# A change to a kernel

A Trainium2 kernel in Tile. Each change is traced through the code before it is run; then its result is given, and at the end why.

## The inputs

From the reference program:

~~~python
D_MODEL = 1024
BATCH = 1
SEQ = 512
DEPTH = 2
HEAD_DIM = 64
ROPE_THETA = 10000.0
NORM_EPS = 1e-6
BLOCK = 128
A_HEADS = 6
IDX_HEADS = 8
IDX_DIM = 64
TOPK_MAX = 256
B_GROUPS = ((128, 1), (512, 4), (2048, 16))
B_HEADS_PER_GROUP = 4
B_HEADS = B_HEADS_PER_GROUP * len(B_GROUPS)
C_HEADS = 8
C_KV_HEADS = 2
C_WINDOW = 128
N_BRANCHES = 3
D_FF = 4 * D_MODEL
IN_WIDTHS = (A_HEADS * HEAD_DIM, HEAD_DIM, HEAD_DIM,
             IDX_HEADS * IDX_DIM, IDX_DIM, IDX_HEADS,
             B_HEADS * HEAD_DIM, B_HEADS * HEAD_DIM, B_HEADS * HEAD_DIM,
             C_HEADS * HEAD_DIM, C_KV_HEADS * HEAD_DIM, C_KV_HEADS * HEAD_DIM,
             N_BRANCHES * D_MODEL)
IN_WIDTH = sum(IN_WIDTHS)
kernel_name = "hybrid_gated_dsa_dilated_sinkswa"
_drawn_inputs = setup_inputs
def setup_inputs(seed: int = 0) -> dict:
    key = jax.random.key(seed)
    ks = jax.random.split(key, 15)
    def normal(k, shape, scale):
        return jax.random.normal(k, shape, jnp.float32) * scale
    def gain(k, shape):
        return 1.0 + 0.05 * jax.random.normal(k, shape, jnp.float32)
    x = normal(ks[0], (BATCH, SEQ, D_MODEL), 1.0)
    positions = jnp.tile(jnp.arange(SEQ, dtype=jnp.int32)[None, :], (BATCH, 1))
    return {
        "x": x,
        "positions": positions,
        "attn_norm": gain(ks[1], (DEPTH, D_MODEL)),
        "w_in": normal(ks[2], (DEPTH, D_MODEL, IN_WIDTH), D_MODEL ** -0.5),
        "idx_k_norm": gain(ks[3], (DEPTH, IDX_DIM)),
        "sinks": normal(ks[4], (DEPTH, C_HEADS), 0.5),
        "w_a": normal(ks[5], (DEPTH, A_HEADS * HEAD_DIM, D_MODEL), (A_HEADS * HEAD_DIM) ** -0.5),
        "w_b": normal(ks[6], (DEPTH, B_HEADS_PER_GROUP * HEAD_DIM, D_MODEL), (B_HEADS_PER_GROUP * HEAD_DIM) ** -0.5),
        "w_c": normal(ks[7], (DEPTH, C_HEADS * HEAD_DIM, D_MODEL), (C_HEADS * HEAD_DIM) ** -0.5),
        "w_o": normal(ks[8], (DEPTH, D_MODEL, D_MODEL), D_MODEL ** -0.5),
        "mlp_norm": gain(ks[9], (DEPTH, D_MODEL)),
        "w_up": normal(ks[10], (DEPTH, D_MODEL, D_FF), D_MODEL ** -0.5),
        "w_down": normal(ks[11], (DEPTH, D_FF, D_MODEL), D_FF ** -0.5),
        "final_norm": gain(ks[12], (D_MODEL,)),
    }
def setup_inputs(seed=0):
    import zlib
    import numpy as np
    out = dict(_drawn_inputs(seed))
    spreads = {}
    factors = {'idx_k_norm': 3.559, 'sinks': 8.0}
    for name, (base, spread) in spreads.items():
        noise = np.random.default_rng([zlib.crc32(name.encode()), seed]).standard_normal(out[name].shape)
        drawn = base * np.exp(spread * noise) if base else spread * noise
        out[name] = __import__('jax').numpy.asarray(drawn.astype(out[name].dtype))
    for name, factor in factors.items():
        out[name] = (out[name] * factor).astype(out[name].dtype)
    return out
~~~

## The kernel

This version passes the check below.

~~~python
import math
from fractions import Fraction
from contextlib import ExitStack
from itertools import chain
import numpy as np
import concourse.bacc as _bacc
import concourse.bass as bass
import concourse.tile as tile
from concourse import mybir
from concourse._compat import with_exitstack
from concourse.bass_utils import run_bass_kernel_spmd
from concourse.masks import make_identity
F32 = mybir.dt.float32
F32R = mybir.dt.float32r
BF16 = mybir.dt.bfloat16
I32 = mybir.dt.int32
AF = mybir.ActivationFunctionType
ALU = mybir.AluOpType
P = 128
T = 512
NT = 4
D = 1024
NK = 8
HD = 64
DEPTH = 2
EPS = 1e-6
NEG = -1.0e30
TAKEN = -3.0e38
TOPK = 128
SC = 0.125
OFF_A, OFF_IQ, OFF_IK = 0, 512, 1024
OFF_BQ, OFF_BK, OFF_BV = 1096, 1864, 2632
OFF_CQ, OFF_CK = 3400, 3912
OFF_G = 4168
def f32(ap):
    return ap.bitcast(F32)
class Trunk:
    def __init__(self, ctx, tc, ins, out, dbg=None):
        self.tc, self.nc, self.ins, self.out = tc, tc.nc, ins, out
        self.dbg = dbg or {}
        pool = lambda n, **kw: ctx.enter_context(tc.tile_pool(name=n, **kw))
        self.cp = pool("cp", bufs=1)
        self.sb = pool("sb", bufs=2)
        self.ps = pool("ps", bufs=2, space=bass.MemoryType.PSUM)
        self.dr = pool("dr", bufs=1, space=bass.MemoryType.DRAM)
        self.n = 0
        self.late = []
    def uid(self, s):
        self.n += 1
        return f"{s}_{self.n}"
    BUFS = dict(a=15, raw=4, hi=5, lo=5, t=6, sg=4, pt=3, lg=3, st=24, mb=3)
    def st(self, shape, tag, dt=F32, bufs=None):
        return self.sb.tile(shape, dt, tag=tag, name=self.uid(tag), bufs=bufs or self.BUFS[tag])
    def arena(self, shape, dt=F32R):
        return self.st(shape, "a", dt)
    def psum(self, shape, tag):
        return self.ps.tile(shape, F32, tag=tag, name=self.uid("ps" + tag),
                            bufs=dict(g=3, l=2, t=2, o=1)[tag])
    def dump(self, name, ap):
        if name in self.dbg:
            self.nc.sync.dma_start(self.dbg[name], ap)
    def make_ident(self):
        self.ident = self.cp.tile([P, P], F32, name="ident")
        make_identity(self.nc, self.ident)
    def norm_consts(self):
        self.mhalf = self.cp.tile([P, 1], F32, name="mhalf")
        self.nc.gpsimd.memset(self.mhalf, -0.5)
    def masks(self):
        nc, cp = self.nc, self.cp
        w = self.st([P, 4, P], "t")
        nc.gpsimd.memset(w, 0.0)
        le, gt, ge, d16 = (w[:, i, :] for i in range(4))
        tri = lambda o, pat, cm, base: nc.gpsimd.affine_select(
            out=o, in_=o, pattern=[[pat, P]], compare_op=ALU.is_ge, fill=NEG,
            base=base, channel_multiplier=cm)
        tri(le, -1, 1, 0)
        tri(gt, 1, -1, -1)
        tri(ge, 1, -1, 0)
        it = self.st([P, P], "t", I32)
        nc.gpsimd.iota(it, pattern=[[-1, P]], base=P, channel_multiplier=1)
        nc.vector.tensor_scalar(it, it, 3, None, op0=ALU.bitwise_and)
        nc.vector.tensor_copy(d16, it)
        nc.vector.tensor_scalar(d16, d16, 0.5, NEG, op0=ALU.is_gt, op1=ALU.mult)
        tri(d16, -1, 1, 0)
        self.m_le = cp.tile([P, P], BF16, name="m_le")
        nc.vector.tensor_copy(self.m_le, le)
        self.m_c = cp.tile([P, 2, P], BF16, name="m_c")
        self.m_b0 = cp.tile([P, 2, P], BF16, name="m_b0")
        self.m_b1 = cp.tile([P, 2, P], BF16, name="m_b1")
        for m, x, y in ((self.m_c, gt, le), (self.m_b0, ge, le), (self.m_b1, le, d16)):
            nc.vector.tensor_copy(m[:, 0, :], x)
            nc.vector.tensor_copy(m[:, 1, :], y)
        sel = cp.tile([4, 2, P], F32, name="sel")
        nc.gpsimd.memset(sel, 1.0)
        for pr in range(2):
            s2 = sel[:, pr, :]
            nc.gpsimd.affine_select(out=s2, in_=s2, pattern=[[1, P]], compare_op=ALU.is_ge,
                                    fill=0.0, base=pr * P, channel_multiplier=-64)
            nc.gpsimd.affine_select(out=s2, in_=s2, pattern=[[-1, P]], compare_op=ALU.is_ge,
                                    fill=0.0, base=63 - pr * P, channel_multiplier=64)
        self.sel = cp.tile([4, 2, P], F32R, name="selr")
        nc.vector.tensor_copy(self.sel, sel)
    def load_positions(self):
        pos = self.cp.tile([P, NT], I32, name="pos")
        self.nc.sync.dma_start(pos, self.ins["positions"].rearrange("o (b p) -> p (o b)", p=P))
        return pos
    def inverse_freqs(self):
        inv = self.cp.tile([P, 32], F32, name="inv")
        vals = (10000.0 ** (-np.arange(32) / 32)).astype(np.float32)
        for i in range(32):
            self.nc.gpsimd.memset(inv[:, i : i + 1], float(vals[i]))
        return inv
    def rope_turns(self, pos, inv):
        v = self.nc.vector
        n = NT * 32
        keep = lambda dt=F32: self.arena([P, n], dt)
        posf = self.cp.tile([P, NT], F32, name="posf")
        yield v.tensor_copy(posf, pos)
        ang = keep()
        yield v.tensor_tensor(
            ang.rearrange("p (b d) -> p b d", d=32), inv.unsqueeze(1).to_broadcast([P, NT, 32]),
            posf.unsqueeze(2).to_broadcast([P, NT, 32]), op=ALU.mult)
        whole = keep(I32)
        yield v.tensor_copy(whole, ang)
        parts = self.arena([P, 4, n], I32)
        yield v.tensor_scalar(parts[:, 0, :], whole, 255, None, op0=ALU.bitwise_and)
        for j in (1, 2):
            yield v.tensor_scalar(parts[:, j, :], whole, 8 * j, 255, op0=ALU.arith_shift_right, op1=ALU.bitwise_and)
        yield v.tensor_scalar(parts[:, 3, :], whole, 24, None, op0=ALU.arith_shift_right)
        pf = self.arena([P, 4, n], F32)
        yield v.tensor_copy(pf, parts)
        wf = keep()
        yield v.tensor_copy(wf, whole)
        s1, s2 = keep(), keep()
        yield v.tensor_tensor(s2, ang, wf, op=ALU.subtract)
        yield v.tensor_scalar(s2, s2, float(np.float32(1 / (2 * math.pi))), None, op0=ALU.mult)
        inv2pi = Fraction(INV_2PI_NUM, 1 << 160)
        for j in range(4):
            c = (inv2pi * (1 << (8 * j))) % 1
            c1 = Fraction(round(c * (1 << 14)), 1 << 14)
            p = pf[:, j, :]
            if j == 0:
                yield v.tensor_scalar(s1, p, float(c1), None, op0=ALU.mult)
            else:
                yield v.scalar_tensor_tensor(s1, p, float(c1), s1, op0=ALU.mult, op1=ALU.add)
            yield v.scalar_tensor_tensor(s2, p, float(np.float32(float(c - c1))), s2, op0=ALU.mult, op1=ALU.add)
        near = keep()
        def wrap(x):
            yield v.tensor_scalar(near, x, ROUND, ROUND, op0=ALU.add, op1=ALU.subtract)
            yield v.tensor_tensor(x, x, near, op=ALU.subtract)
        yield from wrap(s1)
        yield v.tensor_tensor(s1, s1, s2, op=ALU.add)
        yield from wrap(s1)
        q = keep()
        yield v.tensor_scalar(near, s1, 0.25, None, op0=ALU.is_gt)
        yield v.scalar_tensor_tensor(q, s1, 0.25, near, op0=ALU.add, op1=ALU.subtract)
        self.turns = (s1, q)
    def rope_sines(self, s1, s2):
        nc, cp = self.nc, self.cp
        self.cos = cp.tile([P, NT, 64], F32, name="cos")
        self.sin = cp.tile([P, NT, 64], F32, name="sin")
        two_pi = float(np.nextafter(np.float32(2 * math.pi), np.float32(0)))
        s1v, s2v = (s.rearrange("p (b d) -> p b d", d=32) for s in (s1, s2))
        nc.scalar.activation(self.sin[:, :, 32:64], s1v, AF.Sin, scale=two_pi)
        nc.scalar.activation(self.sin[:, :, 0:32], s1v, AF.Sin, scale=-two_pi)
        for h in range(2):
            nc.scalar.activation(self.cos[:, :, h * 32 : h * 32 + 32], s2v, AF.Sin, scale=two_pi)
    def square_sum(self, h, half):
        nc = self.nc
        ss = self.st([P, 1], "st")
        junk = self.st([P, T], "sg")
        nc.scalar.activation(junk, h[:, half * T : half * T + T], AF.Square, accum_out=ss)
        if half == 0:
            nc.vector.tensor_scalar(ss, ss, D * EPS, None, op0=ALU.add)
        return ss
    def norm(self, h, gb, ss0=None):
        nc = self.nc
        ss0 = ss0 if ss0 is not None else self.square_sum(h, 0)
        ss1 = self.square_sum(h, 1)
        ms = self.st([P, 1], "st")
        nc.vector.tensor_scalar(ms, ss1, ss0, 1.0 / D, op0=ALU.add, op1=ALU.mult)
        rs = self.st([P, 1], "st")
        nc.gpsimd.tensor_tensor(rs, ms, self.mhalf, op=ALU.pow)
        yield
        for half in range(2):
            u = self.st([P, T], "t")
            s = slice(half * T, half * T + T)
            nc.vector.scalar_tensor_tensor(u, h[:, s], rs, gb[:, s], op0=ALU.mult, op1=ALU.mult)
            yield u
    def gain(self, ap):
        gb = self.arena([P, D], F32)
        self.nc.sync.dma_start(gb, ap.partition_broadcast(P))
        return gb
    def norm_T_steps(self, h, gb, tb, uT, ss0=None, late=False):
        nc = self.nc
        halves = self.norm(h, gb, ss0)
        next(halves)
        yield
        if late:
            halves = list(halves)
            yield
        pss = [self.transposes(u, 4) for u in halves]
        yield
        for half, ps in enumerate(pss):
            hi = uT["hi"][:, half * 4 : half * 4 + 4, tb * P : (tb + 1) * P]
            lo = uT["lo"][:, half * 4 : half * 4 + 4, tb * P : (tb + 1) * P]
            nc.scalar.copy(hi, ps)
            nc.vector.tensor_tensor(lo, ps, f32(hi), op=ALU.subtract)
        yield
    def norm_T(self, *args):
        g = self.norm_T_steps(*args, late=True)
        next(g)
        next(g)
        self.late.append(g)
    def catch_up(self):
        for g in self.late:
            run(g)
        self.late = []
    def load(self, parts, width, lo_eng=None):
        nc = self.nc
        raw = self.st([P, 1024], "raw")
        for dst, src in parts:
            nc.sync.dma_start(dst(raw), src)
        hi = self.st([P, 1024], "hi", F32R)
        lo = self.st([P, 1024], "lo", F32R)
        nc.scalar.copy(hi[:, :width], raw[:, :width])
        (lo_eng or nc.vector).tensor_tensor(lo[:, :width], raw[:, :width], f32(hi[:, :width]), op=ALU.subtract)
        return hi, lo
    def load_chunk(self, w, k0, nk, cols, pool_tiles=()):
        n = sum(c for _, c in cols)
        out = []
        for k in range(k0, k0 + nk, 2):
            parts = []
            off = 0
            for c0, c in cols:
                def dst(raw, off=off, c=c):
                    return raw[:, : 2 * n].rearrange("p (k n) -> p k n", k=2)[:, :, off : off + c]
                parts.append((dst, w[k * P : (k + 2) * P, c0 : c0 + c].rearrange("(k p) n -> p k n", p=P)))
                off += c
            hi, lo = self.load(parts, 2 * n, self.nc.gpsimd if (k - k0) // 2 in pool_tiles else None)
            for i in range(2):
                out.append((hi[:, i * n : (i + 1) * n], lo[:, i * n : (i + 1) * n]))
        return out
    def mm3(self, out, lhs, rhs, start, stop):
        nc = self.nc
        (lh, ll), (rh, rl) = lhs, rhs
        nc.tensor.matmul(out, lh, rh, start=start, stop=False)
        nc.tensor.matmul(out, lh, rl, start=False, stop=False)
        nc.tensor.matmul(out, ll, rh, start=False, stop=stop)
    def gemm_tok(self, uT, w, cols, tbs, evac, wk=None, pool_tiles=(3,)):
        n = sum(c for _, c in cols)
        wk = wk or self.load_chunk(w, 0, NK, cols, pool_tiles)
        post = None
        for tb in tbs:
            ps = self.psum([P, T], "g")
            for k in range(NK):
                lhs = tuple(uT[x][:, k, tb * P : (tb + 1) * P] for x in ("hi", "lo"))
                self.mm3(ps[:, :n], lhs, wk[k], k == 0, k == NK - 1)
            self.catch_up()
            nxt = evac(tb, ps)
            if post is not None:
                post()
            post = nxt
            yield
        if post is not None:
            post()
            yield
    def rope(self, src, tb, nh, dup=1):
        nc = self.nc
        x = src.rearrange("p (h two d) -> p h two d", two=2, d=32)
        c = self.cos[:, tb : tb + 1, :].to_broadcast([P, nh, 64])
        s = self.sin[:, tb : tb + 1, :].rearrange("p o (two d) -> p o two d", two=2).to_broadcast([P, nh, 2, 32])
        t1 = self.st([P, T], "t")
        t2 = self.st([P, T], "t")
        v1 = t1[:, : nh * 64].rearrange("p (h d) -> p h d", d=64)
        v2 = t2[:, : nh * 64].rearrange("p (h two d) -> p h two d", two=2, d=32)
        nc.vector.tensor_tensor(v1, src.rearrange("p (h d) -> p h d", d=64), c, op=ALU.mult)
        nc.vector.tensor_tensor(v2, x[:, :, ::-1, :], s, op=ALU.mult)
        v2 = t2[:, : nh * 64].rearrange("p (h d) -> p h d", d=64)
        if dup == 1:
            self.last_dve = nc.vector.tensor_tensor(v1, v1, v2, op=ALU.add)
            return t1
        o = self.st([P, T], "t")
        ov = o[:, : nh * dup * 64].rearrange("p (h e d) -> p h e d", e=dup, d=64)
        nc.vector.tensor_tensor(
            ov, v1.unsqueeze(2).to_broadcast([P, nh, dup, 64]),
            v2.unsqueeze(2).to_broadcast([P, nh, dup, 64]), op=ALU.add)
        return o
    def transposes(self, src, n):
        ps = self.psum([P, 4, P], "t")
        for i in range(n):
            self.nc.tensor.transpose(ps[:, i, :], src[:, i * P : (i + 1) * P], self.ident)
        return ps
    def stack_q(self, roped, nh):
        nc = self.nc
        q = self.arena([P, 8, P])[:, :nh, :]
        np_ = nh // 2
        ps = self.transposes(roped, np_)
        for e in range(2):
            src = ps[e * 64 : e * 64 + 64, :np_, :]
            hi = q[0:64, e::2, :]
            nc.scalar.copy(hi, src)
            nc.vector.tensor_tensor(q[64:128, e::2, :], src, f32(hi), op=ALU.subtract)
        return q
    def dup_k(self, roped, n, tb, dst):
        nc = self.nc
        ps = self.transposes(roped, n)
        for i in range(n):
            hi = dst[i][:, 0, tb * P : (tb + 1) * P]
            nc.scalar.copy(hi, ps[:, i, :])
            nc.vector.tensor_tensor(dst[i][:, 1, tb * P : (tb + 1) * P], ps[:, i, :], f32(hi), op=ALU.subtract)
    def stack_v(self, src, dst):
        nc = self.nc
        nc.scalar.copy(dst[:, 0:64], src)
        nc.vector.tensor_tensor(dst[:, 64:128], src, f32(dst[:, 0:64]), op=ALU.subtract)
    def qk(self, out, q, k, c0, n):
        nc = self.nc
        nc.tensor.matmul(out, q, k[:, 0, c0 : c0 + n], start=True, stop=False)
        nc.tensor.matmul(out, q, k[:, 1, c0 : c0 + n], start=False, stop=True)
    def softmax(self, ps_list, masks, n, init=None, sink=None, normalize=True):
        nc = self.nc
        nh = len(ps_list)
        lg = self.st([P, 1024], "lg")
        nm = self.st([P, 4], "st")
        den = self.st([P, 4], "st")
        for i, ps in enumerate(ps_list):
            li = lg[:, i * n : (i + 1) * n]
            self.last_dve = nc.vector.tensor_tensor_reduce(
                out=li, in0=ps, in1=masks[i], scale=-SC, scalar=init[i] if init else 3.0e38,
                op0=ALU.add, op1=ALU.min, accum_out=nm[:, i : i + 1])
        for i in range(nh):
            li = lg[:, i * n : (i + 1) * n]
            nc.scalar.activation(li, li, AF.Exp, bias=nm[:, i : i + 1], scale=-1.0, accum_out=den[:, i : i + 1])
        if sink is not None:
            es = self.st([P, 4], "st")
            nc.vector.tensor_tensor(es[:, :nh], sink, nm[:, :nh], op=ALU.add)
            nc.scalar.activation(es[:, :nh], es[:, :nh], AF.Exp)
            nc.vector.tensor_tensor(den[:, :nh], den[:, :nh], es[:, :nh], op=ALU.add)
        if normalize:
            rd = self.st([P, 4], "st")
            nc.vector.reciprocal(rd[:, :nh], den[:, :nh])
            for i in range(nh):
                li = lg[:, i * n : (i + 1) * n]
                if i % 2:
                    nc.scalar.mul(li, li, rd[:, i : i + 1])
                else:
                    nc.vector.tensor_scalar(li, li, rd[:, i : i + 1], None, op0=ALU.mult)
        return lg, nm, den
    def split_pt(self, ps, n):
        nc = self.nc
        pt = self.st([P, 2, T], "pt", F32R)
        nc.scalar.copy(pt[:, 0, :n], ps)
        self.last_dve = nc.vector.tensor_tensor(pt[:, 1, :n], ps, f32(pt[:, 0, :n]), op=ALU.subtract)
        return pt
    def av_shared(self, pts, vs, n):
        nc = self.nc
        ps = self.psum([P, T], "o")
        for i, (pt, v) in enumerate(zip(pts, vs)):
            nc.tensor.matmul(ps[:, :n], v, pt[:, 0, :n], start=i == 0, stop=False)
            nc.tensor.matmul(ps[:, :n], v, pt[:, 1, :n], start=False, stop=i == len(pts) - 1)
        return ps
    def put_o(self, ps, heads, qb, oT):
        nc = self.nc
        n = len(heads) * P
        t = self.st([P, T], "t")
        nc.scalar.copy(t[0:64, :n], ps[64:128, :n])
        for i, hd in enumerate(heads):
            o = oT(hd // 2)[(hd % 2) * 64 : (hd % 2) * 64 + 64, qb * P : (qb + 1) * P]
            nc.vector.tensor_tensor(o, ps[0:64, i * P : (i + 1) * P], t[0:64, i * P : (i + 1) * P], op=ALU.add)
    def idx_project(self, uT, w, wk=None):
        self.iq = {}
        def ev(tb, ps):
            r = self.rope(ps, tb, 8)
            def post():
                self.iq[tb] = self.stack_q(r, 8)
            return post
        yield from self.gemm_tok(uT, w, [(OFF_IQ, 512)], range(1, NT), ev, wk)
    def small_project(self, uT, w, l):
        nc = self.nc
        self.ikd = self.arena([P, 2, T])
        self.ckd = [self.arena([P, 2, T]) for _ in range(2)]
        self.cv = self.arena([P, NT, 2, P])
        self.iw = {}
        def ev(tb, ps):
            sq = self.st([P, 64], "st64", bufs=4)
            ss = self.st([P, 1], "st")
            nc.scalar.activation(sq, ps[:, 0:64], AF.Square, accum_out=ss)
            ms = self.st([P, 1], "st")
            nc.vector.tensor_scalar(ms, ss, 1.0 / HD, EPS, op0=ALU.mult, op1=ALU.add)
            rs = self.st([P, 1], "st")
            nc.gpsimd.tensor_tensor(rs, ms, self.mhalf, op=ALU.pow)
            ikn = self.st([P, 64], "st64", bufs=4)
            nc.vector.scalar_tensor_tensor(ikn, ps[:, 0:64], rs, self.ikg[l], op0=ALU.mult, op1=ALU.mult)
            iw = self.st([P, 8], "iw", bufs=8)
            nc.vector.tensor_scalar(iw, ps[:, 64:72], float(np.float32(8 ** -0.5)), None, op0=ALU.mult)
            self.iw[tb] = iw
            ck = self.rope(ps[:, 72:200], tb, 2, dup=2)
            for g in range(2):
                self.stack_v(ps[:, 200 + 64 * g : 264 + 64 * g], self.cv[:, tb, g, :])
            ik = self.rope(ikn, tb, 1, dup=2)
            def post():
                self.dup_k(ck, 2, tb, self.ckd)
                self.dup_k(ik, 1, tb, [self.ikd])
            return post
        yield from self.gemm_tok(uT, w, [(OFF_IK, 72), (OFF_CK, 256)], (1, 2, 3, 0), ev)
    def idx_score(self):
        nc = self.nc
        self.score = {}
        a2, a1 = self.arena([P, D], F32), self.arena([P, D], F32)
        accs = {3: a2[:, 0:T], 2: a1[:, 0:T], 1: a2[:, T:D]}
        for qb in (3, 2, 1):
            n = (qb + 1) * P
            acc = accs[qb]
            for h in range(8):
                ps = self.psum([P, T], "l")
                self.qk(ps[:, :n], self.iq[qb][:, h, :], self.ikd, 0, n)
                rel = self.st([P, T], "t")
                nc.scalar.activation(rel[:, :n], ps[:, :n], AF.Relu, scale=SC)
                wcol = self.iw[qb][:, h : h + 1]
                if h == 0:
                    nc.vector.tensor_scalar(acc[:, :n], rel[:, :n], wcol, None, op0=ALU.mult)
                else:
                    nc.vector.scalar_tensor_tensor(acc[:, :n], rel[:, :n], wcol, acc[:, :n], op0=ALU.mult, op1=ALU.add)
                yield
            dg = acc[:, qb * P : n]
            nc.vector.tensor_tensor(dg, dg, self.m_le, op=ALU.add)
            self.score[qb] = acc
            self.dump(f"score{qb}", acc)
            yield
    def topk(self):
        nc = self.nc
        self.mask_a = {0: self.m_le}
        for qb in (1, 2, 3):
            n = (qb + 1) * P
            acc = self.score[qb]
            for r in range(TOPK // 8):
                m8 = self.st([P, 8], "m8", bufs=4)
                with self.tc.issue_after(self.last_dve.ins):
                    nc.vector.max(out=m8, in_=acc[:, :n])
                    nc.vector.match_replace(out=acc[:, :n], in_to_replace=m8, in_values=acc[:, :n], imm_value=TAKEN)
                yield
            mb = self.st([P, T], "mb", BF16)
            nc.vector.tensor_scalar(mb[:, :n], acc[:, :n], -2.0e38, NEG, op0=ALU.is_gt, op1=ALU.mult)
            self.mask_a[qb] = mb
            yield
    def a_project(self, uT, w):
        self.aq = {}
        self.akd = self.arena([P, 2, T])
        self.av = self.arena([P, NT, P])
        def ev(tb, ps):
            self.stack_v(ps[:, 448:512], self.av[:, tb, :])
            r = self.rope(ps[:, :448], tb, 7)
            k2 = self.st([P, T], "t")
            self.nc.vector.tensor_copy(
                k2[:, :P].rearrange("p (e d) -> p e d", e=2),
                r[:, 384:448].unsqueeze(1).to_broadcast([P, 2, 64]))
            def post():
                self.dup_k(k2, 1, tb, [self.akd])
                self.aq[tb] = self.stack_q(r, 6)
            return post
        yield from self.gemm_tok(uT, w, [(OFF_A, 512)], range(NT), ev)
    def a_attend(self):
        nc = self.nc
        self.oA = [self.arena([P, 2, T], F32), self.arena([P, 2, T], F32)]
        oT = lambda p: self.oA[p // 2][:, p % 2, :]
        def unit(qb, h0):
            n = (qb + 1) * P
            lgs, pts = [], []
            def logits():
                for hs in ((h0, h0 + 1), (h0 + 2,)):
                    pss = []
                    for h in hs:
                        ps = self.psum([P, T], "l")
                        self.qk(ps[:, :n], self.aq[qb][:, h, :], self.akd, 0, n)
                        pss.append(ps[:, :n])
                    lg, _, _ = self.softmax(pss, [self.mask_a[qb][:, :n]] * len(hs), n)
                    lgs.extend(lg[:, i * n : (i + 1) * n] for i in range(len(hs)))
            def transpose():
                for sb in range(qb + 1):
                    ps = self.psum([P, 4, P], "t")
                    for i in range(3):
                        nc.tensor.transpose(ps[:, i, :], lgs[i][:, sb * P : (sb + 1) * P], self.ident)
                    pts.append(self.split_pt(ps.rearrange("p h q -> p (h q)")[:, : 3 * P], 3 * P))
            def values():
                ps = self.av_shared(pts, [self.av[:, sb, :] for sb in range(qb + 1)], 3 * P)
                self.put_o(ps, [h0, h0 + 1, h0 + 2], qb, oT)
            return logits, transpose, values
        yield from pipeline([unit(qb, h0) for qb in range(NT) for h0 in (0, 3)])
    def c_project(self, uT, w):
        self.cq = {}
        def ev(tb, ps):
            r = self.rope(ps, tb, 8)
            def post():
                self.cq[tb] = self.stack_q(r, 8)
            return post
        yield from self.gemm_tok(uT, w, [(OFF_CQ, 512)], range(NT), ev)
    def c_attend(self, l):
        nc = self.nc
        nc.gpsimd.tensor_scalar(self.nsink[l], self.sink[l], -1.0, None, op0=ALU.mult)
        self.oC = [self.arena([P, 2, T], F32), self.arena([P, 2, T], F32)]
        oT = lambda p: self.oC[p // 2][:, p % 2, :]
        def unit(qb, g):
            b0 = max(qb - 1, 0)
            nb = qb - b0 + 1
            n = nb * P
            mask = self.m_c.rearrange("p b c -> p (b c)")[:, 2 * P - n :]
            lgs, pts = [], []
            def logits():
                pss = []
                for i in range(4):
                    if i % 2 == 0:
                        ps = self.psum([P, T], "l")
                    o = ps[:, (i % 2) * 256 : (i % 2) * 256 + n]
                    self.qk(o, self.cq[qb][:, 4 * g + i, :], self.ckd[g], b0 * P, n)
                    pss.append(o)
                lg, _, _ = self.softmax(
                    pss, [mask] * 4, n,
                    init=[self.nsink[l][:, 4 * g + i : 4 * g + i + 1] for i in range(4)],
                    sink=self.sink[l][:, 4 * g : 4 * g + 4])
                lgs.append(lg)
            def transpose():
                for sb in range(nb):
                    ps = self.psum([P, 4, P], "t")
                    for i in range(4):
                        nc.tensor.transpose(ps[:, i, :], lgs[0][:, i * n + sb * P : i * n + (sb + 1) * P], self.ident)
                    pts.append(self.split_pt(ps.rearrange("p h q -> p (h q)"), T))
            def values():
                ps = self.av_shared(pts, [self.cv[:, b0 + sb, g, :] for sb in range(nb)], T)
                self.put_o(ps, [4 * g + i for i in range(4)], qb, oT)
            return logits, transpose, values
        yield from pipeline([unit(qb, g) for qb in range(NT) for g in range(2)])
    def b_alloc(self):
        self.stat_n = self.st([P, 2, NT, 4], "bst", bufs=6)
        self.stat_c = self.st([P, 2, NT, 4], "bst", bufs=6)
    def b_project(self, uT, w, pr):
        nc = self.nc
        res = {}
        for which, off in (("v", OFF_BV), ("q", OFF_BQ), ("k", OFF_BK)):
            cols = [(off + g * 256 + pr * P, P) for g in range(3)]
            if which != "v":
                dst = [self.arena([P, 2, T]) for _ in range(3)]
                res[which] = dst
                def ev(tb, ps, dst=dst):
                    r = self.rope(ps[:, :384], tb, 6)
                    def post():
                        pt = self.transposes(r, 3)
                        s = slice(tb * P, (tb + 1) * P)
                        nc.scalar.copy(dst[0][:, 0, s], pt[:, 0, :])
                        nc.vector.tensor_tensor(dst[0][:, 1, s], pt[:, 0, :], f32(dst[0][:, 0, s]), op=ALU.subtract)
                        for g in (1, 2):
                            src = pt[:, g, :].rearrange("p (j r) -> p r j", r=4)
                            hi, lo = (dst[g][:, x, :].rearrange("p (r j) -> p r j", r=4)[:, :, tb * 32 : tb * 32 + 32]
                                      for x in (0, 1))
                            nc.scalar.copy(hi, src)
                            nc.vector.tensor_tensor(lo, src, f32(hi), op=ALU.subtract)
                    return post
            else:
                v0 = self.arena([P, 2, NT, P])
                raw = self.arena([P, NT, 256], F32)
                res["v0"] = v0
                def ev(tb, ps, v0=v0, raw=raw):
                    nc.scalar.copy(v0[:, 0, tb, :], ps[:, 0:P])
                    nc.vector.tensor_tensor(v0[:, 1, tb, :], ps[:, 0:P], f32(v0[:, 0, tb, :]), op=ALU.subtract)
                    t = self.st([P, T], "t")
                    nc.scalar.copy(t[:, :256], ps[:, P:384])
                    nc.sync.dma_start(raw[tb * 32 : tb * 32 + 32, :, :], t[:, :256])
            yield from self.gemm_tok(uT, w, cols, range(NT), ev)
            if which == "v":
                vh = self.arena([P, NT, 256])
                vl = self.arena([P, NT, 256])
                nc.scalar.copy(vh, raw)
                nc.vector.tensor_tensor(vl, raw, f32(vh), op=ALU.subtract)
                res["v1"] = (vh, vl)
        self.b[pr] = res
    def b_attend(self, pr):
        nc = self.nc
        r = self.b[pr]
        ob = self.arena([P, 2, T], F32)
        o0, o1 = ob[:, 0, :], ob[:, 1, :]
        self.ob[pr] = (o0, o1)
        def unit(e, kind, b2, po):
            j = 2 * pr + e
            ep = slice(e * 64, e * 64 + 64)
            q = lambda g, s: tuple(r["q"][g][ep, x, s] for x in (0, 1))
            k = lambda g, s: tuple(r["k"][g][ep, x, s] for x in (0, 1))
            st = self.stat_n if kind == 0 else self.stat_c
            bs = (2 * b2, 2 * b2 + 1)
            nbs = [min(b, 1) + 1 if kind == 0 else 2 for b in bs]
            blocks = [(i, x) for i in range(2) for x in range(nbs[i])]
            tiles = {}
            def logits():
                pss, masks = [], []
                ps = self.psum([P, T], "l")
                for i, b in enumerate(bs):
                    s = slice(b * P, (b + 1) * P)
                    n = nbs[i] * P
                    o = ps[:, i * 256 : i * 256 + n]
                    if kind == 0:
                        self.mm3(o, q(0, s), k(0, slice((b + 1) * P - n, (b + 1) * P)), True, True)
                    else:
                        for g in (1, 2):
                            self.mm3(o[:, (g - 1) * P : g * P], q(g, s), k(g, s), True, True)
                    m = self.m_b0 if kind == 0 else self.m_b1
                    pss.append(o)
                    masks.append(m.rearrange("p b c -> p (b c)")[:, 256 - n :])
                lg = tiles["lg"] = self.st([P, 1024], "lg")
                for i, b in enumerate(bs):
                    self.last_dve = nc.vector.tensor_tensor_reduce(
                        out=lg[:, i * 256 : i * 256 + nbs[i] * P], in0=pss[i], in1=masks[i], scale=-SC,
                        scalar=3.0e38, op0=ALU.add, op1=ALU.min, accum_out=st[:, 0, b, j : j + 1])
                for i, b in enumerate(bs):
                    li = lg[:, i * 256 : i * 256 + nbs[i] * P]
                    nc.scalar.activation(li, li, AF.Exp, bias=st[:, 0, b, j : j + 1], scale=-1.0,
                                         accum_out=st[:, 1, b, j : j + 1])
            def transpose():
                pt = self.psum([P, 4, P], "t")
                for c, (i, x) in enumerate(blocks):
                    a = i * 256 + x * P
                    nc.tensor.transpose(pt[:, c, :], tiles["lg"][:, a : a + P], self.ident)
                n = len(blocks) * P
                tiles["pt"] = self.split_pt(pt.rearrange("p h q -> p (h q)")[:, :n], n)
            def values():
                if b2 == 0:
                    po.append(self.psum([P, T], "o"))
                for c, (i, x) in enumerate(blocks):
                    b = bs[i]
                    if kind == 0:
                        v = tuple(r["v0"][:, y, b - nbs[i] + 1 + x, e * 64 : e * 64 + 64] for y in (0, 1))
                    else:
                        v = tuple(vv[:, b, x * P + e * 64 : x * P + e * 64 + 64] for vv in r["v1"])
                    rhs = tuple(tiles["pt"][:, y, c * P : (c + 1) * P] for y in (0, 1))
                    self.mm3(po[0][0:64, b * P : (b + 1) * P], v, rhs, x == 0, x == nbs[i] - 1)
                if b2 == 1:
                    nc.scalar.copy((o0, o1)[kind][ep, :], po[0][0:64, :])
            return logits, transpose, values
        units = []
        for e in range(2):
            for kind in range(2):
                po = []
                units += [unit(e, kind, b2, po) for b2 in range(2)]
        yield from pipeline(units)
    def b_merge(self):
        nc = self.nc
        v = nc.vector
        cn = self.st([P, 2, NT, 4], "bst", bufs=6)
        for b in range(NT):
            src = self.stat_c[b * 32 : b * 32 + 32, :, :, :].rearrange("p s r j -> p r s j")
            t = self.st([32, NT, 2, 4], "bt", bufs=4)
            v.tensor_copy(t, src)
            nc.sync.dma_start(cn[:, :, b, :], t)
        nm0, d0 = self.stat_n[:, 0], self.stat_n[:, 1]
        nm1, d1 = cn[:, 0], cn[:, 1]
        s16 = lambda: self.st([P, NT, 4], "s16", bufs=12)
        nM = s16()
        v.tensor_tensor(nM, nm0, nm1, op=ALU.min)
        es = []
        for nm in (nm0, nm1):
            e = s16()
            v.tensor_tensor(e, nM, nm, op=ALU.subtract)
            nc.scalar.activation(e, e, AF.Exp)
            es.append(e)
        a, b_ = s16(), s16()
        v.tensor_tensor(a, es[0], d0, op=ALU.mult)
        v.tensor_tensor(b_, es[1], d1, op=ALU.mult)
        v.tensor_tensor(a, a, b_, op=ALU.add)
        rd = s16()
        v.reciprocal(rd, a)
        rows = []
        for e in es:
            v.tensor_tensor(e, e, rd, op=ALU.mult)
        yield
        for e in es:
            ps = self.psum([P, 4, P], "t")
            for b in range(NT):
                nc.tensor.transpose(ps[0:4, b, :], e[:, b, :], self.ident)
            w = self.st([P, 2, T], "pt", F32R)[0:4]
            pf = ps.rearrange("p b q -> p (b q)")[0:4, :]
            nc.scalar.copy(w[:, 0, :], pf)
            v.tensor_tensor(w[:, 1, :], pf, f32(w[:, 0, :]), op=ALU.subtract)
            rows.append(w)
        yield
        self.oB = self.arena([P, 2, T], F32)
        for pr in range(2):
            o0, o1 = self.ob[pr]
            bc = []
            for w in rows:
                ps = self.psum([P, T], "l")
                nc.tensor.matmul(ps, self.sel[:, pr, :], w[:, 0, :], start=True, stop=False)
                nc.tensor.matmul(ps, self.sel[:, pr, :], w[:, 1, :], start=False, stop=True)
                bc.append(ps)
            t = self.st([P, T], "t")
            v.tensor_tensor(t, o0, bc[0], op=ALU.mult)
            t2 = self.st([P, T], "t")
            v.tensor_tensor(t2.rearrange("p (j r) -> p j r", r=4),
                            bc[1].rearrange("p (j r) -> p j r", r=4),
                            o1.rearrange("p (r j) -> p j r", r=4), op=ALU.mult)
            v.tensor_tensor(self.oB[:, pr, :], t, t2, op=ALU.add)
            yield
    def split_o(self):
        nc = self.nc
        self.dump("oA0", self.oA[0]); self.dump("oA1", self.oA[1])
        self.dump("oB", self.oB)
        self.dump("oC0", self.oC[0]); self.dump("oC1", self.oC[1])
        out = []
        for t, n in ((self.oA[0], 2), (self.oA[1], 1), (self.oB, 2), (self.oC[0], 2), (self.oC[1], 2)):
            for i in range(n):
                s = self.arena([P, 2, T])
                nc.scalar.copy(s[:, 0, :], t[:, i, :])
                nc.vector.tensor_tensor(s[:, 1, :], t[:, i, :], f32(s[:, 0, :]), op=ALU.subtract)
                out.append((s[:, 0, :], s[:, 1, :]))
        self.os = (out[0:3], out[3:5], out[5:9])
    def gates(self, uT, w, f, sgs):
        nc = self.nc
        wk = self.load_chunk(w, 0, NK, [(OFF_G + i * D + f * P, P) for i in range(3)], (0, 1, 2, 3))
        for i in range(3):
            ps = self.psum([P, T], "g")
            for k in range(NK):
                lhs = tuple(x[:, i * P : (i + 1) * P] for x in wk[k])
                self.mm3(ps, lhs, (uT["hi"][:, k, :], uT["lo"][:, k, :]), k == 0, k == NK - 1)
                if k == 3:
                    yield
            sg = self.st([P, T], "sg")
            nc.scalar.activation(sg, ps, AF.Tanh, scale=0.5)
            d = self.dr.tile([P, T], F32, name=self.uid("sgd"))
            nc.sync.dma_start(d, sg)
            sgs.append(d)
            yield
    def branches(self, l, f, sgs):
        nc = self.nc
        ins = self.ins
        wa, wb, wc = ins["w_a"][l], ins["w_b"][l], ins["w_c"][l]
        fs = slice(f * P, (f + 1) * P)
        kk = lambda w: w[:, fs].rearrange("(k p) n -> p k n", p=P)
        v3 = lambda raw, a, n: raw[:, a * P : (a + n) * P].rearrange("p (k n) -> p k n", n=P)
        h1 = self.load([(lambda r: v3(r, 0, 3), kk(wa)), (lambda r: v3(r, 3, 2), kk(wb))], 5 * P)
        h2 = self.load([(lambda r: v3(r, 0, 4), kk(wc))], 4 * P)
        sgd, sgs = sgs, []
        for d in sgd:
            t = self.st([P, T], "sg")
            nc.sync.dma_start(t, d)
            sgs.append(t)
        for i, (ws, a, os_) in enumerate(((h1, 0, self.os[0]), (h1, 3, self.os[1]), (h2, 0, self.os[2]))):
            ps = self.psum([P, T], "g")
            for k, o in enumerate(os_):
                lhs = tuple(x[:, (a + k) * P : (a + k + 1) * P] for x in ws)
                self.mm3(ps, lhs, o, k == 0, k == len(os_) - 1)
            nc.vector.scalar_tensor_tensor(sgs[i], sgs[i], 1.0, ps, op0=ALU.add, op1=ALU.mult)
            if i:
                nc.vector.tensor_tensor(sgs[0], sgs[0], sgs[i], op=ALU.add)
        m = self.arena([P, 2, T])
        nc.scalar.activation(m[:, 0, :], sgs[0], AF.Copy, scale=0.5)
        nc.vector.scalar_tensor_tensor(m[:, 1, :], sgs[0], 0.5, f32(m[:, 0, :]), op0=ALU.mult, op1=ALU.subtract)
        self.m.append((m[:, 0, :], m[:, 1, :]))
        yield
    def out_project(self, l, done):
        nc = self.nc
        ss = {}
        for c in range(2):
            wk = self.load_chunk(self.ins["w_o"][l], 0, NK, [(c * T, T)])
            for tb in range(NT):
                s = slice(tb * P, (tb + 1) * P)
                ps = self.psum([P, T], "g")
                for k in range(NK):
                    self.mm3(ps, tuple(x[:, s] for x in self.m[k]), wk[k], k == 0, k == NK - 1)
                self.catch_up()
                hc = self.h[tb][:, c * T : (c + 1) * T]
                nc.vector.tensor_tensor(hc, hc, ps, op=ALU.add)
                if c == 0:
                    ss[tb] = self.square_sum(self.h[tb], 0)
                else:
                    done(tb, ss[tb])
                yield
    def mlp(self, l, uT, done):
        nc = self.nc
        acts, ss = {}, {}
        def finish(i, ps):
            r = self.st([P, T], "t")
            nc.scalar.activation(r, ps, AF.Relu)
            nc.scalar.activation(r, r, AF.Square)
            a = self.arena([P, 2, T])
            nc.scalar.copy(a[:, 0, :], r)
            nc.vector.tensor_tensor(a[:, 1, :], r, f32(a[:, 0, :]), op=ALU.subtract)
            acts[i] = (a[:, 0, :], a[:, 1, :])
        def up_part(wk, i, ps, s):
            for k in range(NK):
                lhs = tuple(x[:, i * P : (i + 1) * P] for x in wk[k])
                self.mm3(ps[:, s], lhs, (uT["hi"][:, k, s], uT["lo"][:, k, s]), k == 0, k == NK - 1)
        def up(c):
            wk = self.load_chunk(self.ins["w_up"][l], 0, NK, [(c * T, T)])
            if c == 0:
                pss = [self.psum([P, T], t) for t in ("g", "g", "l", "l")]
                for half in range(2):
                    for i, ps in enumerate(pss):
                        up_part(wk, i, ps, slice(half * 256, half * 256 + 256))
                        if half:
                            finish(i, ps)
                        elif i == 1:
                            self.catch_up()
                        yield
                return
            for i in range(4):
                ps = self.psum([P, T], "g")
                up_part(wk, i, ps, slice(0, T))
                finish(c * 4 + i, ps)
                yield
        def down(qd):
            for c in range(2):
                wk = self.load_chunk(self.ins["w_down"][l], qd * NK, NK, [(c * T, T)])
                for tb in (1, 2, 3, 0):
                    s = slice(tb * P, (tb + 1) * P)
                    ps = self.psum([P, T], "g")
                    for k in range(NK):
                        self.mm3(ps, tuple(x[:, s] for x in acts[qd * NK + k]), wk[k], k == 0, k == NK - 1)
                    self.catch_up()
                    hc = self.h[tb][:, c * T : (c + 1) * T]
                    nc.vector.tensor_tensor(hc, hc, ps, op=ALU.add)
                    if qd == 3:
                        if c == 0:
                            ss[tb] = self.square_sum(self.h[tb], 0)
                        else:
                            done(tb, ss[tb])
                    yield
        for qd in range(4):
            yield from up(2 * qd)
            yield from up(2 * qd + 1)
            yield from down(qd)
    def new_uT(self):
        return {x: self.sb.tile([P, NK, T], F32R, tag="uT" + x, name=self.uid("uT"), bufs=1) for x in ("hi", "lo")}
    def params(self):
        nc, cp = self.nc, self.cp
        self.ikg, self.sink, self.nsink = [], [], []
        for l in range(DEPTH):
            g = cp.tile([P, 64], F32, name=f"ikg{l}")
            nc.sync.dma_start(g, self.ins["idx_k_norm"][l].partition_broadcast(P))
            s = cp.tile([P, 8], F32, name=f"sink{l}")
            nc.sync.dma_start(s, self.ins["sinks"][l].partition_broadcast(P))
            ns = cp.tile([P, 8], F32, name=f"nsink{l}")
            self.ikg.append(g)
            self.sink.append(s)
            self.nsink.append(ns)
def run(gen):
    for _ in gen:
        pass
def pipeline(units):
    depth = len(units[0])
    for r in range(len(units) + depth - 1):
        for s in reversed(range(depth)):
            if 0 <= r - s < len(units):
                units[r - s][s]()
        yield
def draw(gen, n):
    for _ in range(n):
        next(gen, None)
def merge(*streams):
    order = sorted(((i + 0.5) / n, j) for j, (_, n) in enumerate(streams) for i in range(n))
    for _, j in order:
        next(streams[j][0], None)
def build(tr):
    nc, ins = tr.nc, tr.ins
    x = ins["x"]
    uT = tr.new_uT()
    order = (1, 2, 3, 0)
    hs = {tb: tr.arena([P, D], F32) for tb in order}
    cols = [(OFF_IQ, 512)]
    ET = mybir.EngineType
    with tr.tc.manual_schedule(engines={ET.SP, ET.Activation, ET.DVE}):
        inv = tr.inverse_freqs()
        nc.sync.dma_start(hs[1], x[0, P : 2 * P, :])
        pos = tr.load_positions()
        gb = tr.gain(ins["attn_norm"][0])
        tr.make_ident()
        tr.norm_consts()
        turns = tr.rope_turns(pos, inv)
        steps = {tb: tr.norm_T_steps(hs[tb], gb, tb, uT) for tb in order}
        def angle(n):
            for _ in range(n):
                next(turns, None)
        load = lambda k, pool=(): tr.load_chunk(ins["w_in"][0], k, 2, cols, pool)
        xload = lambda tb: nc.sync.dma_start(hs[tb], x[0, tb * P : tb * P + P, :])
        angle(8)
        next(steps[1])
        angle(2)
        next(steps[1])
        wk = load(0)
        xload(2)
        next(steps[1])
        angle(2)
        next(steps[2])
        wk += load(2)
        angle(4)
        next(steps[2])
        wk += load(4, (0,))
        xload(3)
        next(steps[2])
        angle(2)
        next(steps[3])
        angle(8)
        wk += load(6)
        xload(0)
        next(steps[3])
        next(steps[3])
        next(steps[0])
        run(turns)
        tr.rope_sines(*tr.turns)
        next(steps[0])
        next(steps[0])
        tr.params()
    hd = [x[0, tb * P : (tb + 1) * P, :] for tb in range(NT)]
    for l in range(DEPTH):
        w = ins["w_in"][l]
        tr.b, tr.ob, tr.m = {}, {}, []
        tr.b_alloc()
        sgs = [[] for _ in range(NK)]
        gt = chain(*[tr.gates(uT, w, f, sgs[f]) for f in range(NK)])
        run(tr.idx_project(uT, w, wk if l == 0 else None))
        sp, cp = tr.small_project(uT, w, l), tr.c_project(uT, w)
        draw(sp, NT)
        if l == 0:
            tr.masks()
        draw(cp, 1)
        run(sp)
        merge((tr.idx_score(), 28), (cp, 5))
        tk = tr.topk()
        ca = tr.c_attend(l)
        draw(ca, 1)
        draw(gt, 1)
        merge((ca, 10), (gt, 11))
        merge((tr.b_project(uT, w, 0), 16), (tk, 14))
        ba, bp = tr.b_attend(0), tr.b_project(uT, w, 1)
        merge((ba, 10), (gt, 12), (tk, 12))
        draw(bp, 1)
        run(ba)
        merge((bp, 15), (tk, 14))
        ba, ap = tr.b_attend(1), tr.a_project(uT, w)
        merge((ba, 10), (gt, 12), (tk, 12))
        draw(ap, 1)
        run(ba)
        run(tk)
        merge((ap, 5), (tr.b_merge(), 5))
        merge((tr.a_attend(), 11), (gt, 12))
        run(gt)
        tr.split_o()
        for f in range(NK):
            run(tr.branches(l, f, sgs[f]))
        gb = tr.gain(ins["mlp_norm"][l])
        uT = tr.new_uT()
        tr.h = []
        for tb in range(NT):
            h = tr.arena([P, D], F32)
            nc.sync.dma_start(h, hd[tb])
            tr.h.append(h)
        run(tr.out_project(l, lambda tb, ss: tr.norm_T(tr.h[tb], gb, tb, uT, ss)))
        if l + 1 < DEPTH:
            gb2 = tr.gain(ins["attn_norm"][l + 1])
            uT2 = tr.new_uT()
            hd = [tr.dr.tile([P, D], F32, name=f"h_{l}_{tb}") for tb in range(NT)]
            def done(tb, ss):
                tr.norm_T(tr.h[tb], gb2, tb, uT2, ss)
                nc.sync.dma_start(hd[tb], tr.h[tb])
        else:
            gb2 = tr.gain(ins["final_norm"])
            uT2 = None
            def done(tb, ss):
                halves = tr.norm(tr.h[tb], gb2, ss)
                next(halves)
                for half, u in enumerate(halves):
                    nc.sync.dma_start(tr.out[0, tb * P : (tb + 1) * P, half * T : half * T + T], u)
        run(tr.mlp(l, uT, done))
        uT = uT2
ROUND = 1.5 * 2.0 ** 23
INV_2PI_NUM = 232605209918111709774537830547806037080859518310
@with_exitstack
def tile_trunk(ctx: ExitStack, tc: tile.TileContext, *args, dbg=None):
    ins = dict(zip(_INS, args[:-1]))
    build(Trunk(ctx, tc, ins, args[-1], dbg))
_INS = ["x", "positions", "attn_norm", "w_in", "idx_k_norm", "sinks", "w_a", "w_b", "w_c", "w_o",
        "mlp_norm", "w_up", "w_down", "final_norm"]
_OUT = (1, T, D)
def kernel(**inputs):
    nc = _bacc.Bacc("TRN2", target_bir_lowering=False, num_devices=1)
    arrays, args = {}, []
    for name in _INS:
        a = np.ascontiguousarray(inputs[name])
        arrays[f"in_{name}_dram"] = a
        args.append(nc.dram_tensor(f"in_{name}_dram", a.shape, mybir.dt.from_np(a.dtype), kind="ExternalInput").ap())
    out = nc.dram_tensor("out_0_dram", _OUT, F32, kind="ExternalOutput").ap()
    with tile.TileContext(nc) as tc:
        tile_trunk(tc, *args, out)
    if not nc.is_finalized():
        nc.finalize()
    r = run_bass_kernel_spmd(nc, [arrays], core_ids=[0])
    return r.results[0]["out_0_dram"]
~~~

## The check

Each version is built for the chip and then run in the instruction-level simulator with its race detector on. The run must end, and the outputs must be finite and agree with the reference within bounds. A version can fail by a data race, a semaphore race, a deadlock, NaN or inf, wrong values, a read of memory that it has not written, or a refusal by the build. The simulator fills memory that was never written with NaN and refuses most reads of bytes that still belong to an earlier tile. Tile gives a tile its slot at its first write; tiles of one tag take their slots in the order in which the code first writes them, while other ready work may be reordered; a deadlock over slots is found when the kernel is built. The race detector takes semaphore waits and drains, with what follows from them, as order. Queue order serves between TensorE's matmuls and transposes, except in the row-tile case below; on another engine it does not order a compute instruction's write after an earlier compute instruction's read, whatever the distance. It also counts as data races, when nothing orders them, two engines on one PSUM bank and 32-partition quadrant, reads included; two matmuls from different row tiles of one tiling mode into one bank and quadrant; and two Pool instructions in which different Q7 cores both read or both write the same 16 partitions, the cores being counted from each operand's start partition. A wait on an engine's compute instruction covers its earlier compute instructions. Most reads of SBUF or PSUM bytes last written under another tensor's name are refused, padding included.

## Change 1, to the kernel above

~~~diff
--- before.py
+++ after.py
@@ -923,7 +923,7 @@
         tk = tr.topk()
         ca = tr.c_attend(l)
         draw(ca, 1)
-        draw(gt, 1)
+        draw(gt, 2)
         merge((ca, 10), (gt, 11))
         merge((tr.b_project(uT, w, 0), 16), (tk, 14))
         ba, bp = tr.b_attend(0), tr.b_project(uT, w, 1)
~~~

### Trace

1. There is one hunk: `draw(gt, 1)` becomes `draw(gt, 2)`, before `merge((ca, 10), (gt, 11))`, in both layers. It moves the resume points of `gt`, the chain of eight `gates` generators. Tags touched are `raw` (4), `hi` (5), `lo` (5), PSUM `g` (3) and `sg` (4), plus one DRAM tile per gate. No shape, index or operand changes.

2. Yields per `gates(f)`: for each `i` in 0..2 there is one at `if k == 3: yield` and one after `sgs.append(d)`. That is 6 per f and 48 in all. The old totals after each stage are 1+11=12, then 24, 36 and 48. Each is a multiple of 6, so each stage ends with whole f's. The new totals are 2+11=13, then 25, 37 and 48 with the generator exhausted.

3. What does the extra second draw do at its own place? It finishes `i=0` of f=0: matmuls k=4..7, the Tanh, and the DMA to a fresh DRAM tile. `ca` has drawn only its first unit's logits, which use `l` PSUM, `lg` and `st`. No tag is shared with the gate except PSUM space already partitioned by tag. This closes.

4. What does draw 13, the last of the first merge, do? Draws 1..6 are f=0 and 7..12 are f=1. Draw 13 resumes past f=1's end and enters `gates(f=2)`. It runs `wk = self.load_chunk(w, 0, NK, [... for i in range(3)], (0, 1, 2, 3))`, which writes four `hi` tiles G0..G3 and four `lo` tiles. It then opens a `g` tile for i=0, issues `mm3` for k=0..3 and yields with the group half done.

5. Next in code order is `merge((tr.b_project(uT, w, 0), 16), (tk, 14))`. `gt` is not drawn in it. The first `b_project` pass ("v") calls `gemm_tok`, whose `load_chunk` writes four more `hi` tiles, B0..B3, and four `lo` tiles. Does the half-open PSUM group alone block anything? Its k=4..7 matmuls read only G2, G3 and `uT`, so they are ready and may be reordered ahead. Its Tanh needs an `sg` slot, which `b_project` and `topk` do not use. That bank can therefore be freed early, and the PSUM suspicion alone closes.

6. Can the `hi` tiles be freed as well? `BUFS` gives `hi=5, lo=5`. G0..G3 hold four slots, B0 takes the fifth, and B1 needs one of G0..G3 released. Each G tile has readers in all three i: `lhs = tuple(x[:, i * P : (i + 1) * P] for x in wk[k])`. So release of any G waits for the i=1 and i=2 matmuls.

7. The i=1 matmuls write `ps = self.psum([P, T], "g")`, a new `g` tile. First writes of `g` tiles follow code order. Between i=0 (draw 13) and i=1 (reached in the `b_attend(0)` merge) lie the 12 `g` tiles of `b_project(0)`: v, q and k, each tb 0..3. So i=1's first write must follow all twelve.

8. Run those with three slots. Gate i=0 holds one, and v/tb0 and v/tb1 take two, since their k=0 and k=1 matmuls need only B0. After the gate's Tanh, v/tb2 takes the first slot. v/tb3 needs v/tb0 released. v/tb0 must first accumulate k=2..7, which reads B1..B3, and then be evacuated. B1 has no slot until G0..G3 release one.

9. The circle: B1's write waits for a G release; that waits for gate i=1's matmuls; their `g` tile comes after v/tb3's; v/tb3's slot waits for v/tb0's readers; v/tb0 waits for B1. Could reordering break it? Order within tag `g` is fixed, and every other link is data or slot. `lo` with 5 slots has the same shape. In layer 0 this is already met.

10. Did the earlier count avoid it? At total 12, f=1 has issued all of i=2, so every gate `hi` reader precedes `b_project`'s loads in code. Its slots then free without needing any later `g` tile. The number 11 was matched to the 1, which agrees with step 2.

11. The remaining places: total 25 leaves f=4 open before `draw(bp, 1)`, whose `b_project(1)` weights come next, and 37 leaves f=6 open before `draw(ap, 1)`, whose `a_project` weights follow. Each repeats the same shortage. At 48 the final merge exhausts the gates, and the values would be unchanged if the schedule existed.

12. Ranking: no new unordered access and no changed arithmetic were found. The slot cycle of step 9 does not depend on the schedule and should be found while scheduling at build, before simulation. The forecast is a deadlock over the `hi`/`lo` and `g` slots in layer 0, at `b_project(0)`.

Verdict before the run: it deadlocks (chance of passing: 4 in 100).

### Result

The version deadlocked.

~~~text
DeadlockException: Deadlock detected!
Tile hi_409_1836 (needed by I-1838, InstTensorCopy from kernel.py::226) is waiting for a slot of tag 'hi' of pool 'sb' (bufs=5); all of that tag's slots are held by hi_391_1781, hi_394_1789, hi_397_1797, hi_400_1805, hi_406_1828.
Tile raw_437_2003 (needed by I-2004, InstDMACopy from kernel.py::223) is waiting for a slot of tag 'raw' of pool 'sb' (bufs=4); all of that tag's slots are held by raw_408_1832, raw_411_1840, raw_414_1848, raw_434_1995.
Tile psg_426_1955 (needed by I-1956, InstMatmult from kernel.py::247) is waiting for a slot of tag 'g' of pool 'ps' (bufs=3); all of that tag's slots are held by psg_417_1856, psg_420_1889, psg_423_1922.
If the tiles on a line above must be live at the same time, raise bufs= for their tag or give some of them another tag.
  line 987, in kernel: with tile.TileContext(nc) as tc:
~~~

## Trying a fix

Step 9 found it. `hi_409` is B1; the holders `hi_391`, `hi_394`, `hi_397`, `hi_400` are G0..G3 and `hi_406` is B0. `psg_417`, `psg_420`, `psg_423` are v/tb0..tb2, blocking v/tb3, `psg_426`. `raw_437` waits behind unread `raw_408`, `raw_411`, `raw_414` and `raw_434`.

~~~diff
--- before.py
+++ after.py
@@ -925,5 +925,5 @@
         draw(ca, 1)
         draw(gt, 2)
-        merge((ca, 10), (gt, 11))
+        merge((ca, 10), (gt, 10))
         merge((tr.b_project(uT, w, 0), 16), (tk, 14))
         ba, bp = tr.b_attend(0), tr.b_project(uT, w, 1)
~~~

The early `draw(gt, 2)` stays, and 2+10 restores the total of 12, so f=1 has issued every reader of its `hi` and `lo` tiles before `b_project` loads. Later totals return to 24, 36 and 48, which closes both later places too. Only the interleaving inside the first merge moves, and `c_attend` shares no slot tag with the gates. The remaining risk is a race or a stall from the shifted schedule, which looks small. Chance of passing: 95 in 100.

The patched version passed the check.

The run confirms that 2+10=12 draws before `b_project(0)` let the build and the simulation finish; the patched version was not run on a chip. The patch cures the fault and keeps `draw(gt, 2)`. It gives up the change's net gain of one gate step: the first merge draws 10 instead of 11. Totals of 24, 36 and 48 mend the two later places as well, though no run tested either alone.

## Why change 1 failed

The rule is the stated one: tiles of one tag are first written in the order in which the code writes them. The slot counts `hi=5`, `lo=5` and `g=3` come from the code. Before the change, 1+11=12 draws ended on a whole f, so no gate tile that `b_project(0)` had to displace still waited for a later `g` tile.

On a chip. The build stops while the instructions are being ordered, so no program exists and nothing reaches a chip.

The trace in hindsight. Steps 6 to 9 decided it. Recounted, 6 yields per f, totals of 13, 25 and 37 with exhaustion at 48, and twelve `g` tiles in `b_project(0)` all hold. The message also settles step 5: the half-open gate tile is not among the holders of `g`, so it was released early. Step 9's remark on `lo` is not named by the message, and step 11's two later places were not reached by the failing build. In the patched version both are free of the cycle, with totals of 24 and 36.

To carry over. When a change shifts how many steps are drawn from a generator that holds loaded tiles across yields, add up the draws at each stage boundary. Check whether it stops with those tiles still needed by instructions whose PSUM tiles come, in code order, after another stream's PSUM tiles of the same tag, and whether that stream, to finish and free its PSUM tiles, needs more slots of the held tiles' tag than are left. The two together close the circle when that stream has more PSUM tiles than their tag has slots, as here with twelve `g` tiles against three slots.
